# A change to a kernel

A Trainium2 kernel in raw Bass. Each change is traced through the code before it is run; then its result is given, and at the end why.

## The inputs

From the reference program:

~~~python
D_MODEL = 1024
BATCH = 1
SEQ = 256
DEPTH = 1
HEAD_DIM = 64
BLOCK = 128
DIL_PATTERNS = ((128, 1), (512, 4), (2048, 16))
N_DIL_GROUPS = 3
DIL_HEADS_PER_GROUP = 8
DIL_HEADS = N_DIL_GROUPS * DIL_HEADS_PER_GROUP
DIL_WIDTH = DIL_HEADS * HEAD_DIM
DIL_MERGED = DIL_HEADS_PER_GROUP * HEAD_DIM
SWA_WINDOW = 128
SWA_Q_HEADS = 16
SWA_KV_HEADS = 2
SWA_Q_WIDTH = SWA_Q_HEADS * HEAD_DIM
SWA_KV_WIDTH = SWA_KV_HEADS * HEAD_DIM
IN_WIDTHS = (DIL_WIDTH, DIL_WIDTH, DIL_WIDTH, SWA_Q_WIDTH, SWA_KV_WIDTH, SWA_KV_WIDTH, D_MODEL, D_MODEL)
IN_WIDTH = sum(IN_WIDTHS)
MOE_GROUPS = 4
EXPERTS_PER_GROUP = 8
N_EXPERTS = MOE_GROUPS * EXPERTS_PER_GROUP
TOP_K = 2
D_EXPERT = 512
RMS_EPS = 1e-6
DEPTH_2 = 2
N_EVEN = (DEPTH_2 + 1) // 2
N_ODD = DEPTH_2 // 2
POOL_DIM = D_MODEL // 2
POOL_WINDOWS = (2, 4, 8, 16)
N_POOL_GROUPS = len(POOL_WINDOWS)
POOL_GROUP_DIM = POOL_DIM // N_POOL_GROUPS
MLA_HEADS = 8
QK_NOPE_DIM = 64
QK_ROPE_DIM = 32
QK_DIM = QK_NOPE_DIM + QK_ROPE_DIM
def setup_inputs(seed=0):
    out = dict(first_inputs(seed))
    for name, value in second_inputs(seed + 1).items():
        if name != "x":
            out[name + "_2"] = value
    return out
def setup_inputs(seed=0):
    import zlib
    import numpy as np
    out = dict(_drawn_inputs(seed))
    spreads = {}
    factors = {'b_group': 5.099,
     'b_router': 3.162,
     'ev_norm_2': 4.15,
     'ev_pool_scale_2': 4.615,
     'ev_q_norm_2': 8.0,
     'ev_kv_norm_2': 8.0,
     'od_norm_2': 6.097,
     'od_b_rgate_2': 8.0,
     'od_b_igate_2': 8.0,
     'xa_norm_x_2': 8.0,
     'xa_norm_mem_2': 8.0,
     'ffn_norm_2': 3.079,
     'final_norm_2': 2.782}
    for name, (base, spread) in spreads.items():
        noise = np.random.default_rng([zlib.crc32(name.encode()), seed]).standard_normal(out[name].shape)
        drawn = base * np.exp(spread * noise) if base else spread * noise
        out[name] = __import__('jax').numpy.asarray(drawn.astype(out[name].dtype))
    for name, factor in factors.items():
        out[name] = (out[name] * factor).astype(out[name].dtype)
    return out
~~~

## The kernel

This version passes the check below. Parts that the changes do not touch are left out, as marked.

~~~python
from contextlib import ExitStack
from itertools import product
import numpy as np
import concourse.bass as bass
from concourse import mybir
F32 = mybir.dt.float32
F32R = mybir.dt.float32r
I32 = mybir.dt.int32
ALU = mybir.AluOpType
ACT = mybir.ActivationFunctionType
AX = mybir.AxisListType
P = 128
T = 256
D = 1024
DC = D // P
HD = 64
GROUPS = ((128, 1), (512, 4), (2048, 16))
DIL_HEADS = 8
SWA_HEADS = 16
SWA_WINDOW = 128
# ... lines 21 to 27 stand in the diff
PASSES = TILES + TWICE
FEW = (PAIRS_OUT - 1) // (SLOTS // 2)
def passes(m):
    return (2 * m, 2 * m + 1) if m < TWICE else (m + TWICE,)
D_FF = 2816
MLA_H, NOPE, ROPE, QK = 8, 64, 32, 96
XA_H, XA_HD = 4, 256
EPS = 1e-6
# ... lines 36 to 41 stand in the diff
_at = 0
for _n, _c in (("g_mix", 8), ("g_ffn", 8), ("g_final", 8), ("ev_norm", 8), ("pool_scale", 4), ("q_norm", 2),
               ("kv_norm", 1), ("od_norm", 8), ("conv_w", 32), ("conv_b", 8), ("b_r", 8), ("b_i", 8), ("lam", 8),
# ... lines 45 to 48 left out
def shape_constants():
# ... lines 50 to 53 left out
    for window, dil in GROUPS:
        ok = (back >= 0) & (back <= (window // dil) * dil) & (back % dil == 0)
        pats.append(np.where(ok, back, 1e30))
    pats.append(np.where((back >= 0) & (back <= SWA_WINDOW - 1), back, 1e30))
# ... lines 58 to 81 left out
def build(nc, t, out):
    with ExitStack() as ctx:
        def sb(name, shape, dt=F32):
            return ctx.enter_context(nc.sbuf_tensor(name, shape, dt))
        def sem(name):
            return ctx.enter_context(nc.semaphore(name))
        arena_at = -(-nc.sbuf_base // 32) * 32
        arena = sb("arena", [P, 62 * T])
        def over(name, at, shape, dt):
            return nc.alloc_sbuf_tensor_at(name, shape, dt, offset=arena_at + 4 * at)
        raw = [sb(f"raw{i}", [P, UNIT]) for i in range(RAW)]
        whi = [sb(f"whi{i}", [P, UNIT], F32R) for i in range(HL)]
        wlo = [sb(f"wlo{i}", [P, UNIT], F32R) for i in range(HL)]
# ... lines 95 to 102 left out
        rows = sb("rows", [P, SWA_HEADS + N_GRP + N_EXP])
# ... lines 104 to 106 left out
        ps = ctx.enter_context(nc.psum_tensor("ps", [P, 8, 512], F32))
# ... lines 108 to 118 left out
        def area(at, *shape):
            n = int(np.prod(shape))
            v = arena[:, at:at + n]
            if len(shape) == 2:
                v = v.rearrange("p (a b) -> p a b", a=shape[0])
            elif len(shape) == 3:
                v = v.rearrange("p (a b c) -> p a b c", a=shape[0], b=shape[1])
            return v
# ... lines 127 to 134 left out
        route = area(50 * T, PAIRS_OUT + P + N_EXP + 1)
        row_no, before = route[:, 0:PAIRS_OUT], route[:, PAIRS_OUT:PAIRS_OUT + P]
        exp_no = route[:, PAIRS_OUT + P:PAIRS_OUT + P + N_EXP]
        place = route[0:N_EXP, PAIRS_OUT + P + N_EXP:]
# ... lines 139 to 152 left out
        table_i = area(58 * T + 720, PASSES + N_EXP).bitcast(I32)
        start_i, order_i = table_i[:, 0:PASSES], table_i[:, PASSES:]
# ... lines 155 to 162 stand in the diff
        got_h = [xh[:, 4 * b:4 * b + 4, :].rearrange("p a t -> p (a t)").rearrange("p (k s) -> p k s", k=DC)
                 for b in range(2)]
        got_l = [xl[:, 4 * b:4 * b + 4, :].rearrange("p a t -> p (a t)").rearrange("p (k s) -> p k s", k=DC)
# ... lines 166 to 176 left out
        xb = over("xb", 33 * T, [P, DC, 2, T], F32R)
# ... lines 178 to 182 left out
        early_h = over("early_h", 16 * T, [P, DC, T], F32R)
        early_l = over("early_l", 24 * T, [P, DC, T], F32R)
# ... lines 185 to 187 left out
        put = c2[:, T + QK:T + 3 * QK].rearrange("p (a b) -> p a b", a=2)
        freq = c2[:, T + 3 * QK:T + 3 * QK + 2]
# ... lines 190 to 203 stand in the diff
        dve_step = sem("dve_step")
        silu_done, hid_ready, ah_ready, al_ready = (sem("silu_done"), sem("hid_ready"),
                                                                sem("ah_ready"), sem("al_ready"))
        att_scored, att_biased, att_max, att_exp, att_probs = (sem("att_scored"), sem("att_biased"), sem("att_max"),
                                                               sem("att_exp"), sem("att_probs"))
        third_scored = sem("third_scored")
        att_turned, att_pt, att_mixed, att_out = sem("att_turned"), sem("att_pt"), sem("att_mixed"), sem("att_out")
        def sems(names):
            return [sem(n) for n in names.split()]
# ... lines 213 to 217 left out
        rows_chosen, gath_mm, gath_h, gath_l, tails_set, starts_there, win_h, win_l = sems(
            "rows_chosen gath_mm gath_h gath_l tails_set starts_there win_h win_l")
        store_go = sem("store_go")
        r_silu, r_hid, r_hid_mm, r_hid_h, r_hid_l, r_y, y_stored, y_scaled, y_summed, y_turned = sems(
            "r_silu r_hid r_hid_mm r_hid_h r_hid_l r_y y_stored y_scaled y_summed y_turned")
        y_landed = [sem(f"y_landed{a}") for a in range(4)]
        x_summed, sums_there = sem("x_summed"), sem("sums_there")
# ... lines 225 to 236 left out
        pool_step = sem("pool_step")
        mem_again = sem("mem_again")
        lam_abs, lam_exp, lam_scale, lru_half, lru_r, lru_i, lru_x, lru_a, lru_kept, lru_t, lru_t_max, lru_root = sems(
            "lam_abs lam_exp lam_scale lru_half lru_r lru_i lru_x lru_a lru_kept lru_t lru_t_max lru_root")
        left_out, right_out = sem("left_out"), sem("right_out")
        gain_landed, ident_there = sem("gain_landed"), sem("ident_there")
        fin_squared, fin_mean, fin_root, fin_col, fin_gained = sems("fin_squared fin_mean fin_root fin_col fin_gained")
        units = []
        def kview(w):
            return w.rearrange("(k p) n -> p k n", p=P)
        def cut(w, kc, step, n=None):
# ... lines 248 to 272 left out
        moe = len(units)
# ... lines 274 to 295 left out
        units.append((kview(t["ev_w_q_up_2"][0]), 2, 768))
        memory_weights(5)
        u_kvup = len(units)
        units.append((kview(t["ev_w_kv_up_2"][0]), 1, 1024))
        memory_weights(6)
        u_pool = len(units)
        units.append((t["ev_pool_w_2"][0].rearrange("g p n -> p g n"), 4, P))
# ... lines 303 to 308 left out
        for w in ("od_w_rgate_2", "od_w_igate_2"):
            units.append((t[w][0].rearrange("h (k p) n -> p (h k) n", p=P), DC, 256))
        u_kv.append([u_early])
        for a in range(1, 8):
            u_kv[1].append(len(units))
            units.append((kv_second[:, :, a * 256:a * 256 + 256], DC, 256))
        u_odo = cut(t["od_w_out_2"][0], DC, 256)
# ... lines 316 to 321 stand in the diff
            return units[u][1] * units[u][2] if units[u] else UNIT
        def score_bank(step, g):
            if step["kind"] == "dil":
# ... lines 325 to 327 left out
                elif g == 2:
                    bank, at = 1, step["head"] * T
            else:
                bank, at = g, step["qt"] * T if step["kind"] == "swa" else 0
# ... lines 332 to 339 stand in the diff
            if kind == "dil":
                sl = slopes(24)
                for pair, qt, head in product(range(DIL_HEADS // 2), range(2), range(2)):
# ... lines 343 to 345 left out
                        for g in range(3):
                            c = 4 * g + hh // 2
                            sc.append([(qd[lo:lo + HD, c, qt * P:qt * P + P], kd[lo:lo + HD, c, 0:nk])])
                            bi.append((g, float(sl[8 * g + hh]) * 8.0))
                            for kt in range(qt + 1):
                                pv.append((vd[:, kt, (8 * g + hh) * HD:(8 * g + hh + 1) * HD], g, kt))
                        steps.append(dict(nk=nk, qt=qt, scores=sc, bias=bi, merged=True, sink=None, scale=0.125,
                                          kind=kind, head=head, pv=[(lo, 0, pv)], last=hh % 2 == 1 and qt == 1,
                                          y=[qd[:, hh // 2, :]]))
            elif kind == "swa":
# ... lines 356 to 411 left out
        S = [scr[:, b * 768:(b + 1) * 768].rearrange("p (g k) -> p g k", g=3) for b in range(3)]
# ... lines 413 to 419 left out
        lc_h, lc_l = over("lc_h", 41 * T, [P, 4, T], F32R), over("lc_l", 45 * T, [P, 4, T], F32R)
        og_h, og_l = over("og_h", 54 * T, [P, DC, T], F32R), over("og_l", 25 * T, [P, DC, T], F32R)
# ... lines 422 to 427 left out
        @block.sync
        def _(sp):
# ... lines 430 to 448 stand in the diff
                with sp.Fori(0, (n - 1) // 2) as i:
                    load(p0 + 2, g(i, 1), i=i)
# ... lines 451 to 465 left out
            def expert(j, i=None):
                at = order_i[0:1, j:j + 1] if i is None else order_i[0:1, bass.ds(i * LOOP + j, 1)]
                return sp.value_load(at, min_val=0, max_val=N_EXP - 1)
            def load_experts(p0):
                sp.wait_ge(starts_there, 1)
# ... lines 471 to 505 left out
            while u < len(units):
# ... lines 507 to 513 left out
                else:
                    if u == u_ev[0]:
                        sp.wait_ge(y_stored, 16 * PASSES)
                    elif u == u_ev[1]:
                        for a in range(4):
                            sp.wait_ge(y_landed[a], 16)
                    load(u, units[u][0])
                    u += 1
                if u == RAW:
                    sp.dma_start(c1[:], t["const1"]).then_inc(consts_landed, 16)
                    sp.dma_start(rows[:, 0:16], t["sinks"].partition_broadcast(P)).then_inc(consts_landed, 16)
                    sp.dma_start(rows[:, 16:52], t["b_route"].partition_broadcast(P)).then_inc(consts_landed, 16)
            for tt in range(2):
                for half, done in ((0, left_out), (1, right_out)):
                    sp.wait_ge(done, tt + 1)
                    sp.dma_start(out[tt * P:tt * P + P, 512 * half:512 * half + 512],
                                 y_fin[:, tt, half, :]).then_inc(out_landed, 16)
            sp.wait_ge(out_landed, 64)
        @block.tensor
        def _(pe):
            st = dict(lin=0, sq=0, step=0, xl=0, y=0, fresh=False, third=0)
            def high_in(u, i=None, step=6):
                pe.wait_ge(hi_ready, (0 if i is None else i * step) + u + 1)
            def low_in(u, i=None, step=6):
                pe.wait_ge(lo_ready, (0 if i is None else i * step) + u + 1)
# ... lines 539 to 574 left out
            def feature_unit(u, hsrc=None, lsrc=None, half=None, bank=None):
                hsrc, lsrc = hsrc or xh, lsrc or xl
                _, kc, n = units[u]
# ... lines 578 to 597 left out
            def fourth_unit(u, part):
                _, kc, n = units[u]
# ... lines 600 to 609 left out
            def token_unit(u, part=None, parts=1):
                _, kc, n = units[u]
# ... lines 612 to 653 left out
            def opening(o, u, h, l, both=False, bank=5):
                kc, n = (units[u][1], units[u][2]) if units[u] else (DC, T)
# ... lines 656 to 788 left out
            def gated(p0, n, trio):
# ... lines 790 to 830 left out
                def x_by_rows():
                    pe.wait_ge(ident_there, 1)
                    split_in()
                    for tt in range(2):
                        for c in range(DC):
                            o = ps[:, 2 * tt + c // 4, (c % 4) * P:(c % 4) * P + P]
                            rows = slice(tt * P, tt * P + P)
# ... lines 838 to 888 left out
                    down(p0 + 3 * at + 1, at - 1, trio + at)
                    at += 1
# ... lines 891 to 904 stand in the diff
                    wh, wl = wview(whi, u, 4, 512), wview(wlo, u, 4, 512)
                    four = slice(4 * part, 4 * part + 4)
# ... lines 907 to 913 stand in the diff
                            pe.wait_ge(win_h, add + s - 1)
                            pe.wait_ge(win_l, add + s - 1)
                            if m < HEAVY:
                                pe.wait_ge(r_silu, s - 1)
                        h, l = rows[s]
                        o = ps[:, s % 2 + 2 * up, :]
                        for k in range(4):
                            nc.tensor.matmul(o, h[:, k, :], wh[:, k, :], start=part == 0 and k == 0, stop=False)
                            if m < HEAVY:
                                nc.tensor.matmul(o, l[:, k, :], wh[:, k, :], start=False, stop=False)
                    low_in(u, i, 6 * LOOP)
                    for s in passes(m):
                        for k in range(4):
                            mm = nc.tensor.matmul(ps[:, s % 2 + 2 * up, :], rows[s][0][:, k, :], wl[:, k, :], start=False,
# ... lines 928 to 933 left out
                def turn_hidden(m, i=None):
                    add = 0 if i is None else i * LOOP
                    first = passes(m)[0]
                    if m >= HEAVY:
                        pe.wait_ge(pair_out, add + m - HEAVY + 1)
# ... lines 939 to 955 left out
                def down(half, u, m, i=None):
# ... lines 957 to 969 left out
                    if half == 0:
                        pe.wait_ge(r_hid_l if m < HEAVY else r_hid_h, add + last + 1)
# ... lines 972 to 995 left out
                for c in range(4):
                    gather(c, False)
                pe.wait_ge(xl_ready, st["xl"])
                for c in range(4):
                    gather(c, True)
# ... lines 1001 to 1014 stand in the diff
                    tile(m)
                with pe.Fori(0, (TILES - HEAVY - 3) // LOOP) as i:
                    for m in range(HEAVY + 1, HEAVY + 1 + LOOP):
                        tile(m, i)
                for m in range(HEAVY + 1 + (TILES - HEAVY - 3) // LOOP * LOOP, TILES):
                    tile(m)
                turn_hidden(TILES - 1)
                down(0, p0 + 6 * TILES - 2, TILES - 1)
                down(1, p0 + 6 * TILES - 1, TILES - 1)
            o = lin_bank()
            wh, wl = wview(whi, 0, DC, 256), wview(wlo, 0, DC, 256)
# ... lines 1026 to 1286 left out
            def evo_unit(u):
                wh, wl = wview(whi, u, DC, 256), wview(wlo, u, DC, 256)
                to = lin_bank()
                blocks = [[(wh[:, k, b * P:b * P + P], wl[:, k, b * P:b * P + P], *evo_in(k)) for k in range(DC)]
                          for b in range(2)]
                high_first([to[:, b, :] for b in range(2)], blocks, u).then_inc(unit_used, 1)
# ... lines 1293 to 1415 left out
            for a in range(2):
                u = u_rg + a
                weights_in(u)
                wh, wl = wview(whi, u, DC, 256), wview(wlo, u, DC, 256)
# ... lines 1420 to 1438 left out
            gated(ffn[1][0], ffn[1][1], trio0[1])
        @block.scalar
# ... lines 1441 to 1452 stand in the diff
                    st["hi"] += 1
            def split_high(src, dst, used=None):
# ... lines 1455 to 1459 left out
                nc.scalar.activation(dst, src, ACT.Copy).then_inc(xh_ready, 1)
# ... lines 1461 to 1466 left out
            def high_pair(a, gain, high):
                for c in (2 * a, 2 * a + 1):
                    last = nc.scalar.activation(high[:, c, :], x[:, c, :], ACT.Copy, scale=vcol(gain, c))
# ... lines 1470 to 1534 left out
            def copy_turned(s, step, PT):
# ... lines 1536 to 1542 left out
                if n > 4:
                    last = nc.scalar.activation(PT[s % 2][:, 4:n, :],
                                                ps[:, 3, 0:(n - 4) * P].rearrange("p (b q) -> p b q", q=P), ACT.Copy)
# ... lines 1546 to 1556 left out
            def attend_two(PT, weights, fill_out):
# ... lines 1558 to 1564 left out
                    copy_turned(s + 1, steps_a[s + 1], PT)
                    if s:
                        fill_out(s // 2 - 1)
# ... lines 1568 to 1581 stand in the diff
                    nc.scalar.activation(sil[s % 2], ps[:, s % 2, :], ACT.Silu).then_inc(r_silu, 1)
                def gate_out(u, s, i=None):
                    act.wait_ge(unit_used, (0 if i is None else i * (6 * LOOP)) + u)
                    nc.scalar.activation(sil[s % 2], ps[:, s % 2, :], ACT.Copy)
                def up_out(u, s, i=None):
                    act.wait_ge(unit_used, (0 if i is None else i * (6 * LOOP)) + u)
                    nc.scalar.activation(hid[s % 2], ps[:, 2 + s % 2, :], ACT.Copy).then_inc(pair_out, 1)
# ... lines 1589 to 1591 left out
                def y_there(u, m, i=None):
                    act.wait_ge(unit_used, (0 if i is None else i * (6 * LOOP)) + u)
                    first, w = passes(m)[0], P if m < HEAVY else SLOTS
                    for s in passes(m):
# ... lines 1596 to 1598 left out
                        nc.scalar.activation(y_out[s % 2][0:w, :], ps[0:w, at:at + 2, :].rearrange("p b n -> p (b n)"),
                                             ACT.Copy).then_inc(r_y, 1)
                def hidden_high(m, i=None):
                    add, first = 0 if i is None else i * LOOP, passes(m)[0]
                    if m >= HEAVY:
                        act.wait_ge(r_hid, add + first + 1)
                        nc.scalar.activation(hid_h[first % 2][:, :, 0:SLOTS],
                                             hid[first % 2][:, 0:256].rearrange("p (k s) -> p k s", k=4),
                                             ACT.Copy).then_inc(r_hid_h, 1)
                        return
                    for s in passes(m):
                        act.wait_ge(r_hid_mm, add + s + 1)
                        nc.scalar.activation(hid_h[s % 2], ps[:, 6 + s - first, :].rearrange("p (k s) -> p k s", k=4),
                                             ACT.Copy).then_inc(r_hid_h, 1)
                def tile_twice(m):
                    u = p0 + 6 * m - 2
                    ahead = passes(m + 1)
                    row = [row_start(s) for s in ahead]
# ... lines 1617 to 1631 left out
                def tile(m, i=None):
# ... lines 1633 to 1636 left out
                    if more:
                        row = row_start(s + 1, i)
# ... lines 1639 to 1643 left out
                    if m > HEAVY:
# ... lines 1645 to 1661 left out
                hi(p0)
                for c in range(4, DC):
# ... lines 1664 to 1671 stand in the diff
                hi(p0 + 3)
                hi(p0 + 4)
# ... lines 1674 to 1676 left out
                for m in range(1, HEAVY + 2):
                    tile(m)
                with act.Fori(0, (TILES - HEAVY - 4) // LOOP) as i:
                    for m in range(HEAVY + 2, HEAVY + 2 + LOOP):
                        tile(m, i)
                for m in range(HEAVY + 2 + (TILES - HEAVY - 4) // LOOP * LOOP, TILES):
                    tile(m)
                u = p0 + 6 * TILES
                def mem_high(a):
                    for c in (2 * a, 2 * a + 1):
                        last = nc.scalar.activation(xh[:, c, :], mem_first[:, c, :], ACT.Copy, scale=vcol("xa_m0", c))
                    last.then_inc(xh_ready, 1)
                    st["split"] += 1
                y_there(u - 2, TILES - 2)
# ... lines 1691 to 1704 left out
            def y_scale(tt):
                act.wait_ge(y_landed[2 * tt], 16)
                first = y_back[:, 2 * tt, :]
                nc.scalar.activation(first, first, ACT.Copy, scale=gates[:, tt, 0:1]).then_inc(y_scaled, 1)
            def gated(p0, n, trio):
# ... lines 1710 to 1712 left out
                def high(j, ready, used=None, i=None):
# ... lines 1714 to 1716 left out
                    nc.scalar.activation(ah[:, 2 * (j % 2):2 * (j % 2) + 2, :],
                                         hid[j % 2].rearrange("p (c t) -> p c t", c=2), ACT.Copy).then_inc(ah_ready, 1)
# ... lines 1719 to 1727 left out
                if trio:
                    act.wait_ge(unit_used, p0)
                    nc.scalar.activation(xh[:], x[:], ACT.Copy).then_inc(xh_ready, 1)
# ... lines 1731 to 1753 left out
            nc.scalar.activation(sm[:, 2, 23:24], ones[:, 0:1], ACT.Sqrt)
            act.wait_ge(vec_landed, 16)
# ... lines 1756 to 1762 stand in the diff
            for b in range(4):
                nc.scalar.activation(hbuf[:, 2 * b:2 * b + 2, :], x[:, 2 * b:2 * b + 2, :],
# ... lines 1765 to 1770 left out
            def tokens_out(n):
# ... lines 1772 to 1775 left out
                for tt in range(2):
                    last = nc.scalar.activation(vd[:, tt, (n - 12) * 256:(n - 11) * 256],
                                                ps[:, 6 + m % 2, tt * T:(tt + 1) * T], ACT.Copy, scale=rcol[:, tt:tt + 1])
# ... lines 1779 to 1843 left out
            nc.scalar.activation(k_early, ps[:, 4, :].rearrange("p (c t) -> p c t", c=2),
                                 ACT.Copy).then_inc(kswap_or_early_there, 1)
# ... lines 1846 to 1905 left out
            nc.scalar.activation(mq[0:QK, :, :], ps[0:QK, 0:4, :].rearrange("p b (c t) -> p (b c) t", c=2),
                                 ACT.Copy).then_inc(mq_there, 1)
# ... lines 1908 to 1910 left out
            nc.scalar.activation(mk[0:NOPE, :, :], ps[0:NOPE, 0:4, :].rearrange("p b (c t) -> p (b c) t", c=2),
                                 ACT.Copy).then_inc(mk_there, 1)
            act.wait_ge(pooled_there, 1)
            act.wait_ge(unit_used, u_kvup + 1)
            nc.scalar.activation(mv, ps[:, 4:6, :], ACT.Copy).then_inc(kv_out, 1)
# ... lines 1916 to 1934 left out
            def high_m(c):
                st["split"] += 1
                act.wait_ge(att_mixed, base + 2 * c + 2)
                nc.scalar.activation(ah[:, c, :], ps[:, 4 + c % 2, 0:T], ACT.Copy).then_inc(xh_ready, 1)
# ... lines 1939 to 1946 left out
            nc.scalar.activation(xh[:, 0:4, :], ypool, ACT.Copy).then_inc(xh_ready, 1)
# ... lines 1948 to 1959 left out
            def cross(l):
# ... lines 1961 to 1968 left out
                def out_high(h):
                    act.wait_ge(att_mixed, base + 2 * h + 2)
                    nc.scalar.activation(xh[:, 2 * h:2 * h + 2, :], ps[:, 4 + h % 2, :].rearrange("p (c t) -> p c t", c=2),
                                         ACT.Copy).then_inc(xh_ready, 1)
# ... lines 1973 to 2063 left out
            def fin_right(tt):
                act.wait_ge(fin_col, tt + 1)
                act.wait_ge(fin_gained, 2 * tt + 2)
                nc.scalar.activation(y_fin[:, tt, 1, :], y_fin[:, tt, 1, :], ACT.Copy,
# ... lines 2068 to 2077 left out
        def _(dve):
            st = dict(lo=0, lin=0, step=0, split=0, norm=0, chain=0, y=0, sums=0, top=moe)
# ... lines 2080 to 2083 left out
                dve.wait_ge(dve_step, st["chain"])
            def lo(u, i=None, step=6):
                dve.wait_ge(hi_ready, (0 if i is None else i * step) + (u + 1))
# ... lines 2087 to 2093 stand in the diff
                    lo(st["lo"])
                    st["lo"] += 1
            def split_low(src, high, low, used=None):
# ... lines 2097 to 2100 left out
                v.tensor_tensor(low, src, high.bitcast(F32), ALU.subtract).then_inc(xl_ready, 1)
            def low_pair(a, gain, high, low):
                st["split"] += 1
                dve.wait_ge(xh_ready, st["split"])
                for c in (2 * a, 2 * a + 1):
                    last = v.scalar_tensor_tensor(out=low[:, c, :], in0=x[:, c, :], scalar=vcol(gain, c),
                                                  in1=high[:, c, :].bitcast(F32), op0=ALU.mult, op1=ALU.subtract)
                last.then_inc(xl_ready, 1)
            def split_lows(src, used=None, high=None, low=None):
                for k in range(0, DC, 2):
                    split_low(src[:, k:k + 2, :], (high or xh)[:, k:k + 2, :], (low or xl)[:, k:k + 2, :], used)
# ... lines 2112 to 2117 left out
            def norm(src, c, width, gain, dst=None, squared=False, done=None, at=0, bank=5, between=None,
# ... lines 2119 to 2125 left out
                to = hbuf if dst is None else dst
                high, low = parts or (xh, xl)
# ... lines 2128 to 2138 left out
            def root(width, to, bank=5, col=0):
# ... lines 2140 to 2142 left out
                v.reciprocal(to, to).then_inc(ms_ready, 1)
# ... lines 2144 to 2287 left out
            def attend_two(y_of, between):
# ... lines 2289 to 2304 left out
                out(n - 1)
                dve.wait_ge(att_out, st["y"])
# ... lines 2307 to 2322 stand in the diff
                def hidden_turned(s, i=None):
                    dve.wait_ge(r_silu, (0 if i is None else i * LOOP) + s + 1)
                    v.tensor_tensor(hid[s % 2][:, 0:256], ps[:, 6, 256:512], sil[s % 2][:, 0:256],
                                    ALU.mult).then_inc(r_hid, 1)
                def hidden_low(m, i=None):
                    add, first = 0 if i is None else i * LOOP, passes(m)[0]
                    if m >= HEAVY:
                        dve.wait_ge(r_hid_h, add + first + 1)
                        v.tensor_tensor(hid_l[first % 2][:, :, 0:SLOTS],
                                        hid[first % 2][:, 0:256].rearrange("p (k s) -> p k s", k=4),
                                        hid_h[first % 2][:, :, 0:SLOTS].bitcast(F32), ALU.subtract).then_inc(r_hid_l, 1)
                        return
                    for s in passes(m):
                        dve.wait_ge(r_hid_h, add + s + 1)
                        v.tensor_tensor(hid_l[s % 2], ps[:, 6 + s - first, :].rearrange("p (k s) -> p k s", k=4),
                                        hid_h[s % 2].bitcast(F32), ALU.subtract).then_inc(r_hid_l, 1)
                def tile_twice(m):
                    u = p0 + 6 * m - 2
                    ahead = passes(m + 1)
                    row = [row_start(s) for s in ahead]
# ... lines 2343 to 2348 left out
                    window(ahead[0], m + 1, row[0])
# ... lines 2350 to 2352 left out
                    for s, r in zip(ahead[1:], row[1:]):
                        window(s, m + 1, r)
                    lo(u + 6)
                    lo(u + 7)
                def tile(m, i=None):
# ... lines 2358 to 2360 left out
                    more = m < TILES - 1
                    if more:
                        row = row_start(s + 1, i)
                    lo(u + 2, i, 6 * LOOP)
                    if m > HEAVY:
                        hidden_turned(s - 1, i)
                    lo(u + 3, i, 6 * LOOP)
                    lo(u + 4, i, 6 * LOOP)
# ... lines 2369 to 2375 stand in the diff
                    lo(u + 6, i, 6 * LOOP)
                    if more:
# ... lines 2378 to 2380 left out
                lo(p0)
                lo(p0 + 1)
# ... lines 2383 to 2390 stand in the diff
                lo(p0 + 4)
                dve.wait_ge(first_done, 1)
# ... lines 2393 to 2396 left out
                for m in range(1, HEAVY + 2):
                    tile(m)
                with dve.Fori(0, (TILES - HEAVY - 4) // LOOP) as i:
                    for m in range(HEAVY + 2, HEAVY + 2 + LOOP):
                        tile(m, i)
                for m in range(HEAVY + 2 + (TILES - HEAVY - 4) // LOOP * LOOP, TILES):
                    tile(m)
                u = p0 + 6 * TILES
                def mem_low(a):
                    st["split"] += 1
                    dve.wait_ge(xh_ready, st["split"])
                    for c in (2 * a, 2 * a + 1):
                        last = v.scalar_tensor_tensor(out=xl[:, c, :], in0=mem_first[:, c, :], scalar=vcol("xa_m0", c),
                                                      in1=xh[:, c, :].bitcast(F32), op0=ALU.mult, op1=ALU.subtract)
# ... lines 2411 to 2430 left out
            def softplus():
                lam = vec[:, VECS["lam"][0]:VECS["lam"][0] + 8]
                row = lambda k: lsm[:, k, :]
                link(v.tensor_scalar(row(5), lam, -1.0, None, ALU.mult))
                v.tensor_tensor(row(0), row(5), lam, ALU.max).then_inc(lam_abs, 1)
# ... lines 2436 to 2448 left out
                v.tensor_scalar(row(7), row(4), LRU_C / 2, None, ALU.mult).then_inc(lam_scale, 1)
# ... lines 2450 to 2452 left out
            def gated(p0, n, trio, gain=None):
# ... lines 2454 to 2482 left out
                def low(j, g, used=None, i=None):
# ... lines 2484 to 2486 left out
                    v.tensor_tensor(al[:, 2 * (j % 2):2 * (j % 2) + 2, :],
                                    hid[j % 2].rearrange("p (c t) -> p c t", c=2),
                                    ah[:, 2 * (j % 2):2 * (j % 2) + 2, :].bitcast(F32),
                                    ALU.subtract).then_inc(al_ready, 1)
# ... lines 2491 to 2531 left out
            for q in range(4):
# ... lines 2533 to 2535 left out
                else:
                    dve.wait_ge(hi_ready, 1)
                cols = slice(512 * q, 512 * q + 512)
                v.tensor_tensor(wlo[0][:, cols], raw[0][:, cols], whi[0][:, cols].bitcast(F32),
                                ALU.subtract).then_inc(first_or_early_lo if q < 3 else lo_ready, 1)
# ... lines 2541 to 2668 left out
            v.tensor_tensor(col(4, 4), gl, wide(0, 4), ALU.subtract).then_inc(route_grp, 1)
# ... lines 2670 to 2680 left out
            v.tensor_tensor(col(23), col(22), col(20), ALU.subtract).then_inc(route_two, 1)
# ... lines 2682 to 2702 left out
            row = table_f[0:1, :]
# ... lines 2704 to 2709 left out
            v.tensor_copy(table_i[0:1, :], row).then_inc(starts_there, 1)
            v.tensor_tensor(both, ident[:, 0:SLOTS], ident[:, SLOTS:], ALU.add).then_inc(both_set, 1)
# ... lines 2712 to 2735 left out
            def fold(to, done):
                link(v.tensor_tensor(to[:, 0:4, :], to[:, 0:4, :], to[:, 4:8, :], ALU.add))
                link(v.tensor_tensor(to[:, 0:2, :], to[:, 0:2, :], to[:, 2:4, :], ALU.add))
                v.tensor_tensor(to[:, 0, :], to[:, 0, :], to[:, 1, :], ALU.add).then_inc(done, 1)
# ... lines 2740 to 2848 left out
            def low_m(c):
                st["split"] += 1
                dve.wait_ge(xh_ready, st["split"])
                v.tensor_tensor(al[:, c, :], ps[:, 4 + c % 2, 0:T], ah[:, c, :].bitcast(F32),
                                ALU.subtract).then_inc(xl_ready, 1)
# ... lines 2854 to 2870 left out
            def cross(l):
# ... lines 2872 to 2881 left out
                def out_low(h):
# ... lines 2883 to 2885 left out
                    v.tensor_tensor(xl[:, two, :], ps[:, 4 + h % 2, :].rearrange("p (c t) -> p c t", c=2),
                                    xh[:, two, :].bitcast(F32), ALU.subtract).then_inc(xl_ready, 1)
# ... lines 2888 to 3005 left out
        def _(pool):
# ... lines 3007 to 3015 left out
                pool.wait_ge(pool_step, st["step"])
            g = nc.gpsimd
# ... lines 3018 to 3025 stand in the diff
                return min(P, PAIRS_OUT // (m + 1) - part * P)
            def store(s, n):
                row = row_start(s)
# ... lines 3029 to 3033 left out
                pool.dma_start(compact[bass.ds(row, n), :], y_out[s % 2][0:n, :]).then_inc(y_stored, 16)
            pool.wait_ge(starts_there, 1)
            for m in range(TILES):
# ... lines 3037 to 3043 stand in the diff
            for tt in range(2):
                for k in range(2):
                    pool.indirect_dma_start(y_back[:, 2 * tt + k, :], None, compact[0:PAIRS_OUT, :],
                                            bass.IndirectOffsetOnAxis(rows_i[:, tt, k:k + 1], 0)).then_inc(y_landed[2 * tt + k], 16)
# ... lines 3048 to 3058 left out
            for dst, quarter in ((a1, 0.0), (a0, 0.25)):
                link(g.tensor_scalar(n, dst, float(1 / (2 * np.pi)), quarter, ALU.mult, ALU.add))
                link(g.tensor_scalar(n, n, magic, None, ALU.add))
                link(g.tensor_scalar(n, n, magic, None, ALU.subtract))
# ... lines 3063 to 3126 left out
~~~

## The check

Each version is built for the chip and then run in the instruction-level simulator with its race detector on. The run must end, and the outputs must be finite and agree with the reference within bounds. A version can fail by a data race, a semaphore race, a deadlock, NaN or inf, wrong values, a read of memory that it has not written, or a refusal by the build. The simulator fills memory that was never written with NaN and refuses most reads of bytes that still belong to an earlier tile.

## Change 1, to the kernel above

~~~diff
--- before.py
+++ after.py
@@ -21,7 +21,7 @@
 N_EXP, N_GRP, D_EXP = 32, 4, 512
 TILES = N_EXP
 PAIRS_OUT = 2 * T
-LOOP = 2
+LOOP = 4
 SLOTS = 64
 TWICE = (PAIRS_OUT - 1) // P
 HEAVY = (PAIRS_OUT - 1) // SLOTS
@@ -36,6 +36,7 @@
 LRU_C = 8.0
 FAR = -1e30
 RAW = 6
+DEEP = 8
 HL = 3
 UNIT = 2048
 VECS = {}
@@ -155,8 +156,10 @@
         both = area(58 * T + 960, SLOTS)
         zeros = area(60 * T + 320, P)
         WIDE = PAIRS_OUT + P
-        xc_h = over("xc_h", 0, [P, DC, WIDE], F32R)
-        xc_l = over("xc_l", 20 * T, [P, DC, WIDE], F32R)
+        xc = over("xc", 0, [P, DC, WIDE], F32)
+        first_h = over("first_h", 20 * T, [P, DC, 2 * P], F32R)
+        first_l = over("first_l", 28 * T, [P, DC, 2 * P], F32R)
+        raw += [area((20 + 8 * b) * T, UNIT) for b in range(DEEP - RAW)]
         chosen_rows = over("chosen_rows", 44 * T, [P, 2, PAIRS_OUT], F32R)
         y_out = [area(40 * T, D), area(54 * T, D)]
         y_back = area(24 * T, 4, D)
@@ -190,14 +193,14 @@
         icnt = c2[:, T + 3 * QK + 2:].rearrange("p (g t) -> p g t", g=4)
         posf = area(53 * T, T)
         mem_rstd = area(52 * T, T)
-        raw_landed = [sem(f"raw_landed{i}") for i in range(RAW)]
+        first_or_deep_landed = [sem(f"first_or_deep_landed{q}") for q in range(4)]
+        raw_landed = [sem(f"raw_landed{i}") for i in range(RAW)] + first_or_deep_landed[0:DEEP - RAW]
         hi_ready, lo_ready, unit_used = sem("hi_ready"), sem("lo_ready"), sem("unit_used")
         lin_evac = [sem("lin_evac0"), sem("lin_evac1")]
         x_landed = [sem(f"x_landed{b}") for b in range(4)]
         consts_landed, second_landed = sem("consts_landed"), sem("second_landed")
         vec_landed, out_landed, x_again = sem("vec_landed"), sem("out_landed"), sem("x_again")
         ones_set, first_squared = sem("ones_set"), sem("first_squared")
-        first_landed = [sem(f"first_landed{q}") for q in range(4)]
         first_or_early_hi, first_or_early_lo = sem("first_or_early_hi"), sem("first_or_early_lo")
         sq_ready, ss_ready, ms_ready, rstd_ready = sem("sq_ready"), sem("ss_ready"), sem("ms_ready"), sem("rstd_ready")
         h_ready, xh_ready, xl_ready = sem("h_ready"), sem("xh_ready"), sem("xl_ready")
@@ -316,6 +319,16 @@
         u_xa.append(second_attention(1))
         ffn.append(gated_ffn(1))
         trio0 = [0, ffn[0][1]]
+        deep_from, deep_to = moe + 12, moe + 6 * TILES
+        slot, landings, taken_by = [], [], []
+        uses, last_user = [0] * RAW + [1] * (DEEP - RAW), [None] * DEEP
+        for u in range(len(units)):
+            a = (u - deep_from) % DEEP if deep_from <= u < deep_to else None
+            slot.append(u % RAW if a is None else (deep_from + a) % RAW if a < RAW else a)
+            taken_by.append(last_user[slot[u]])
+            last_user[slot[u]] = u
+            uses[slot[u]] += u > 0
+            landings.append(16 * uses[slot[u]])
         def wview(buf, u, kc, n):
             return buf[u % HL][:, 0:kc * n].rearrange("p (k n) -> p k n", k=kc)
         def usize(u):
@@ -332,8 +345,8 @@
                 if step["kind"] in ("xa", "mla"):
                     bank, at = step["qt"], g * step["nk"]
             return ps[:, bank, at:at + step["nk"]]
-        def gather_bank(c, low):
-            return c if low else 4 + c % 4
+        def gather_bank(c):
+            return 4 + c if c < 4 else 2 + (c - 4)
         compact = nc.dram_tensor("compact_y", (WIDE, D), F32, kind="Internal").ap()
         def attention(kind, l=0):
             steps = []
@@ -430,19 +443,21 @@
             sp.dma_start(vec[:, 0:NV], t["vecs"]).then_inc(vec_landed, 16)
             def load(u, src, i=None, step=6):
                 if i is not None:
-                    sp.wait_ge(lo_ready, i * step + (u - RAW + 1))
+                    sp.wait_ge(lo_ready, i * step + taken_by[u] + 1)
+                elif taken_by[u] is not None:
+                    sp.wait_ge(lo_ready, taken_by[u] + 1)
                 elif u >= RAW:
-                    sp.wait_ge(lo_ready, u - RAW + 1)
+                    sp.wait_ge(lo_ready, deep_from)
                 kc, n = src.shape[1], src.shape[2]
                 if i is None and u == 0:
                     for q in range(4):
                         sp.dma_start(x[:, 2 * q:2 * q + 2, :],
                                      kview(t["xT"])[:, 2 * q:2 * q + 2, :]).then_inc(x_landed[q], 16)
                         sp.dma_start(raw[0][:, 512 * q:512 * q + 512].rearrange("p (k n) -> p k n", k=2),
-                                     src[:, 2 * q:2 * q + 2, :]).then_inc(first_landed[q], 16)
+                                     src[:, 2 * q:2 * q + 2, :]).then_inc(first_or_deep_landed[q], 16)
                     return
-                sp.dma_start(raw[u % RAW][:, 0:kc * n].rearrange("p (k n) -> p k n", k=kc),
-                             src).then_inc(raw_landed[u % RAW], 16)
+                sp.dma_start(raw[slot[u]][:, 0:kc * n].rearrange("p (k n) -> p k n", k=kc),
+                             src).then_inc(raw_landed[slot[u]], 16)
             def load_gated(p0, n, g, uu, d):
                 load(p0, g(0, 0))
                 load(p0 + 1, uu(0, 0))
@@ -891,14 +906,16 @@
                 down(p0 + 3 * n - 1, n - 1, trio + n, last=True)
             def experts(p0):
                 def gather(c, low):
-                    o = ps[:, gather_bank(c, low), :]
-                    if c >= 4 and not low:
-                        pe.wait_ge(gath_h, c - 3)
+                    o = ps[:, gather_bank(c), :]
+                    if c >= 6 and not low:
+                        pe.wait_ge(gath_h, (2, 3)[c - 6])
+                        pe.wait_ge(gath_l, (1, 3)[c - 6])
                     src = tok_l if low else tok_h
                     for tt in range(2):
-                        mm = nc.tensor.matmul(o, src[:, tt, c * P:c * P + P], chosen_rows[:, tt, :], start=tt == 0,
-                                              stop=tt == 1)
-                    mm.then_inc(gath_mm, 1)
+                        mm = nc.tensor.matmul(o, src[:, tt, c * P:c * P + P], chosen_rows[:, tt, :],
+                                              start=tt == 0 and not low, stop=tt == 1 and low)
+                    if low:
+                        mm.then_inc(gath_mm, 1)
                 def unit(u, m, up, part, i=None):
                     add = 0 if i is None else i * LOOP
                     high_in(u, i, 6 * LOOP)
@@ -907,7 +924,7 @@
                     rows = {}
                     for s in passes(m):
                         if m == 0:
-                            rows[s] = xc_h[:, :, s * P:s * P + P][:, four, :], xc_l[:, :, s * P:s * P + P][:, four, :]
+                            rows[s] = first_h[:, four, s * P:s * P + P], first_l[:, four, s * P:s * P + P]
                         else:
                             rows[s] = got_h[s % 2][:, four, :], got_l[s % 2][:, four, :]
                         if m and not up and not part:
@@ -1001,14 +1018,14 @@
                 pe.wait_ge(starts_there, 1)
                 for c in range(4, 8):
                     gather(c, False)
-                pe.wait_ge(gath_l, 4)
+                    gather(c, True)
+                pe.wait_ge(gath_l, 6)
                 pe.wait_ge(both_set, 1)
                 unit(p0, 0, 0, 0)
-                pe.wait_ge(gath_h, 8)
-                for c in range(4, 8):
-                    gather(c, True)
+                pe.wait_ge(gath_h, 9)
+                pe.wait_ge(gath_l, 9)
                 unit(p0 + 1, 0, 1, 0)
-                pe.wait_ge(gath_l, 8)
+                pe.wait_ge(gath_l, 12)
                 unit(p0 + 2, 0, 0, 1)
                 unit(p0 + 3, 0, 1, 1)
                 for m in range(1, HEAVY + 1):
@@ -1441,12 +1458,12 @@
         def _(act):
             st = dict(hi=0, lin=0, step=0, split=0, want=0, norm=0, sums=0, top=moe)
             def hi(u, i=None, step=6):
-                act.wait_ge(raw_landed[u % RAW],
-                            (0 if i is None else i * (step // 6 * 16)) + 16 * (u // RAW + (u % RAW > 0)))
+                act.wait_ge(raw_landed[slot[u]],
+                            (0 if i is None else i * (16 * step // (RAW if step == 6 else DEEP))) + landings[u])
                 if i is not None or u >= HL:
                     act.wait_ge(unit_used, (0 if i is None else i * step) + (u - HL + 1))
                 n = usize(u)
-                nc.scalar.activation(whi[u % HL][:, 0:n], raw[u % RAW][:, 0:n], ACT.Copy).then_inc(hi_ready, 1)
+                nc.scalar.activation(whi[u % HL][:, 0:n], raw[slot[u]][:, 0:n], ACT.Copy).then_inc(hi_ready, 1)
             def ahead(u):
                 while st["hi"] < min(u + HL, st["top"]):
                     hi(st["hi"])
@@ -1568,14 +1585,16 @@
                 st["step"] += n
             def experts(p0):
                 def gathered(c):
-                    act.wait_ge(gath_mm, c + 1 if c < 4 else c + 5)
-                    nc.scalar.activation(xc_h[:, c, 0:PAIRS_OUT], ps[:, gather_bank(c, False), :], ACT.Copy).then_inc(gath_h, 1)
+                    act.wait_ge(gath_mm, c + 1)
+                    nc.scalar.activation(first_h[:, c, :], ps[:, gather_bank(c), 0:2 * P], ACT.Copy).then_inc(gath_h, 1)
+                    if c % 2 == 0:
+                        nc.scalar.activation(xc[:, c, 0:PAIRS_OUT], ps[:, gather_bank(c), :], ACT.Copy).then_inc(gath_h, 1)
                 def row_start(m, i=None):
                     at = start_i[0:1, m:m + 1] if i is None else start_i[0:1, bass.ds(i * LOOP + m, 1)]
                     return act.value_load(at, min_val=0, max_val=PAIRS_OUT)
                 def window(s, m, row):
                     w = P if m < HEAVY else SLOTS
-                    nc.scalar.activation(got_h[s % 2][:, :, 0:w], xc_h[:, :, bass.ds(row, w)],
+                    nc.scalar.activation(got_h[s % 2][:, :, 0:w], xc[:, :, bass.ds(row, w)],
                                          ACT.Copy).then_inc(win_h, 1)
                 def silu(u, s):
                     act.wait_ge(unit_used, u)
@@ -1664,8 +1683,9 @@
                     gathered(c)
                 hi(p0 + 1)
                 hi(p0 + 2)
-                act.wait_ge(gath_h, 8)
-                act.wait_ge(tails_set, 2)
+                act.wait_ge(gath_h, 12)
+                act.wait_ge(gath_l, 12)
+                act.wait_ge(tails_set, 1)
                 act.wait_ge(starts_there, 1)
                 for s in passes(1):
                     window(s, 1, row_start(s))
@@ -1756,7 +1776,7 @@
             for q in range(4):
                 act.wait_ge(x_landed[q], 16)
                 high_pair(q, "g_mix", xh)
-                act.wait_ge(first_landed[q], 16)
+                act.wait_ge(first_or_deep_landed[q], 16)
                 nc.scalar.activation(whi[0][:, 512 * q:512 * q + 512], raw[0][:, 512 * q:512 * q + 512],
                                      ACT.Copy).then_inc(first_or_early_hi if q < 3 else hi_ready, 1)
             st["split"] += 4
@@ -2087,7 +2107,7 @@
                 if i is not None or u >= HL:
                     dve.wait_ge(unit_used, (0 if i is None else i * step) + (u - HL + 1))
                 n = usize(u)
-                v.tensor_tensor(wlo[u % HL][:, 0:n], raw[u % RAW][:, 0:n], whi[u % HL][:, 0:n].bitcast(F32),
+                v.tensor_tensor(wlo[u % HL][:, 0:n], raw[slot[u]][:, 0:n], whi[u % HL][:, 0:n].bitcast(F32),
                                 ALU.subtract).then_inc(lo_ready, 1)
             def ahead(u):
                 while st["lo"] < min(u + HL, st["top"]):
@@ -2307,16 +2327,20 @@
                 st["step"] += n
             def experts(p0):
                 def gathered(c):
-                    dve.wait_ge(gath_mm, c + 5 if c < 4 else c + 9)
-                    v.tensor_copy(xc_l[:, c, 0:PAIRS_OUT], ps[:, gather_bank(c, True), :]).then_inc(gath_l, 1)
+                    dve.wait_ge(gath_h, c + 2 + c // 2)
+                    v.tensor_tensor(first_l[:, c, :], ps[:, gather_bank(c), 0:2 * P], first_h[:, c, :].bitcast(F32),
+                                    ALU.subtract).then_inc(gath_l, 1)
+                    if c % 2 == 1:
+                        v.tensor_copy(xc[:, c, 0:PAIRS_OUT], ps[:, gather_bank(c), :]).then_inc(gath_l, 1)
                 def row_start(m, i=None):
                     at = start_i[0:1, m:m + 1] if i is None else start_i[0:1, bass.ds(i * LOOP + m, 1)]
                     return dve.value_load(at, min_val=0, max_val=PAIRS_OUT)
-                def window(s, m, row):
-                    if m < HEAVY:
-                        v.tensor_copy(got_l[s % 2], xc_l[:, :, bass.ds(row, P)]).then_inc(win_l, 1)
-                    else:
-                        v.tensor_copy(got_h[s % 2][:, :, SLOTS:], xc_l[:, :, bass.ds(row, SLOTS)]).then_inc(win_l, 1)
+                def window(s, m, row, i=None):
+                    w = P if m < HEAVY else SLOTS
+                    dve.wait_ge(win_h, (0 if i is None else i * LOOP) + s - 1)
+                    to = got_l[s % 2] if m < HEAVY else got_h[s % 2][:, :, SLOTS:]
+                    v.tensor_tensor(to, xc[:, :, bass.ds(row, w)], got_h[s % 2][:, :, 0:w].bitcast(F32),
+                                    ALU.subtract).then_inc(win_l, 1)
                 def hidden(s):
                     dve.wait_ge(r_silu, s + 1)
                     v.tensor_tensor(hid[s % 2], ps[:, 2 + s % 2, :], sil[s % 2], ALU.mult).then_inc(r_hid, 1)
@@ -2369,7 +2393,7 @@
                     hidden_low(m - 1, i)
                     lo(u + 5, i, 6 * LOOP)
                     if more:
-                        window(s + 1, m + 1, row)
+                        window(s + 1, m + 1, row, i)
                     if m < HEAVY:
                         dve.wait_ge(unit_used, u + 4)
                         hidden(s)
@@ -2383,8 +2407,9 @@
                 for c in range(4, DC):
                     gathered(c)
                 lo(p0 + 2)
-                dve.wait_ge(gath_l, 8)
-                dve.wait_ge(tails_set, 2)
+                dve.wait_ge(gath_l, 12)
+                dve.wait_ge(gath_h, 12)
+                dve.wait_ge(tails_set, 1)
                 for s in passes(1):
                     window(s, 1, row_start(s))
                 lo(p0 + 3)
@@ -3018,8 +3043,7 @@
             pool.wait_ge(gath_mm, 2)
             link(g.memset(zeros, 0.0))
             wide_zeros = zeros.unsqueeze(1).broadcast_to([P, DC, P])
-            g.tensor_copy(xc_h[:, :, PAIRS_OUT:], wide_zeros).then_inc(tails_set, 1)
-            g.tensor_copy(xc_l[:, :, PAIRS_OUT:], wide_zeros).then_inc(tails_set, 1)
+            g.tensor_copy(xc[:, :, PAIRS_OUT:], wide_zeros).then_inc(tails_set, 1)
             def row_start(s):
                 return pool.value_load(start_i[0:1, s:s + 1], min_val=0, max_val=PAIRS_OUT)
             def rows_of(m, part):
@@ -3037,7 +3061,7 @@
                 for part, s in enumerate(passes(m)):
                     store(s, rows_of(m, part))
                 if m == TWICE:
-                    pool.wait_ge(gath_mm, 16)
+                    pool.wait_ge(gath_mm, 8)
                     pool.dma_start(mem_first, kview(t["memT"])).then_inc(mem_landed, 16)
                     pool.dma_start(posf.bitcast(I32), t["positions_2"].partition_broadcast(P)).then_inc(second_landed, 16)
             pool.wait_ge(y_stored, 16 * PASSES)
~~~

### Trace

1. The diff, hunk by hunk.
- `LOOP` 2 to 4; `DEEP = 8`.
- `xc` (F32) replaces `xc_h`/`xc_l`; new `first_h` at 20T, `first_l` at 28T; `raw[6]`, `raw[7]` at 20T and 28T.
- `first_or_deep_landed[0:2]` also serve as `raw_landed[6:8]`.
- Tables `slot`, `landings`, `taken_by`; `gather_bank(c)`.
- SP `load`: waits and slot.
- PE `gather`: high and low accumulate in one bank; new `gath_h`/`gath_l` waits; `first_h`/`first_l` for m = 0.
- ACT `hi`, `gathered`, `window`, waits.
- DVE `lo`, `gathered`, `window` (subtract, wait on `win_h`), waits.
- Pool: one tail copy, `gath_mm` 8.

2. Constants. PAIRS_OUT = 512, TWICE = 3, HEAVY = 7, TILES = 32. `deep_from = moe + 12`, `deep_to = moe + 192`: 180 deep units. One loop trip is `6 * LOOP` = 24 units, 3 uses of each of 8 slots. `16 * 24 // 8` = 48 matches; for step 6, `16 * 6 // 6` = 16 as before. Outside the deep range `landings[u]` is 16 times the uses with u > 0, the old formula. Slots 6 and 7 start at 1 use for the prologue's 16, so their first deep landing is 32. The counts agree.

3. Slots. With r = `deep_from % 6`, a = 0..5 gives slots r..r+5 mod 6. The deep range ends at a = 179 % 8 = 3. `deep_to % 6` = r, so the first unit afterwards takes slot r, last used by a = 176, and `taken_by` holds that user. `lo_ready >= taken_by + 1` implies the ACT read too, since `lo` waits `hi_ready >= u + 1`. Each slot has one DMA in flight per semaphore. The PE loop runs (32-7-3)//4 = 5 trips over m = 8..27, then 28..31; ACT and DVE run 21//4 = 5 trips over m = 9..28, then 29..31. All lie in the deep range, and 24 units or 4 passes keep `u % HL`, the slot and `s % 2` periodic. The SP loop bounds in `load_experts` are left out.

4. Is `first_h`/`first_l` free when `raw[6]`, `raw[7]` land? Each is 8 × 256 = 2048 elements = 8T, the same bytes as the raw slots. The first use has `taken_by` None and waits `lo_ready >= deep_from`. That means `lo(moe + 11)` finished, which waited `unit_used >= moe + 9`, past units p0..p0+3 that read `first_*`. `y_back` at 24T..40T is filled after `y_stored` reaches `16 * PASSES`, after the last expert unit has been consumed. The wait on `deep_from` closes the overlap.

5. Counts of the gather semaphores. `gath_mm` rises once per c, to 8. `gath_h` after `first_h[c]`: c=0 gives 1 (xc 2), c=1 gives 3, c=2 gives 4 (xc 5), c=3 gives 6, c=4 gives 7 (8), c=5 gives 9, c=6 gives 10 (11), c=7 gives 12. DVE waits `c + 2 + c // 2` = 2, 3, 5, 6, 8, 9, 11, 12, in each case the last ACT read of that bank, so ACT and DVE never share a bank. `gath_l` after each c: 1, 3, 4, 6, 7, 9, 10, 12. Totals of 12 match the waits. Pool's `gath_mm >= 8` is reachable.

6. Banks. c = 0..3 use banks 4, 5, 6, 7. `2 + (c - 4)` gives banks 2, 3, 4, 5 for c = 4..7. c=6 reuses bank 4 after `gath_h >= 2`, `gath_l >= 1`; c=7 reuses bank 5 after 3 and 3. Those are the readers of c=0 and c=1. Each group has one `start` in its own bank, and the low pass accumulates onto it.

7. Unit p0 (up 0, part 0) writes `ps[:, s % 2 + 2 * up, :]` for s in `passes(0)` = (0, 1): banks 0, 1. It reads `first_*[0:4]` after `gath_l >= 6`. Unit p0+1 writes banks 2, 3, holders of c=4, 5, after 9 and 9, exactly their last readers. Unit p0+2 reads chunks 4..7 after `gath_l >= 12`, which implies `gath_h >= 12`. Banks 4 and 5 are drained by then. No collision on PSUM here.

8. Early writes into the arena. Does anything still read 0..36T when `gathered(0)` writes? The old ACT wrote `xc_h[:, 0]` at `gath_mm >= 1`, after the high gather of c=0 only, and DVE wrote `xc_l` at 20T from `gath_mm >= 5`. Now `gath_mm` = 1 comes after four high gathers and the low gather of c=0, the old count 5. Every write into 0..20T and 20T..36T therefore starts no earlier than a write into the same ranges did. The chunk layout differs: `first_l[0]` at 28T is written at old count 5, where `xc_l` reached 28T only with c=3 (27.5T..), old count 8. The places of `tok_h`, `tok_l` are left out. They are read through the last gather while `xc_l[0:4]` (20T..30T) was being written, so they lie outside 20T..30T. For 30T..36T: `first_l[c]` sits at (28+c)T, and c=2 and c=3 can be written before the last gather ends, while old `xc_l[4..7]` were written after `gath_mm` 13..16. An overlap of `tok_l` there cannot be shown from the printed lines.

9. Pool tails. `pool.wait_ge(gath_mm, 2)` is unchanged in value and now later in time. The tail columns 512..640 of `xc` are written once, `tails_set` reaches 1, and both readers wait for 1. Columns 0..512 come from ACT (even c) and DVE (odd c); both engines wait `gath_h` 12 and `gath_l` 12, own semaphore included.

10. DVE `window`. It reads `got_h[s % 2][:, :, 0:w]` after `win_h >= s - 1 + add`. Windows begin at `passes(1)` = (2, 3): s=2 waits 1, s=3 waits 2, the same count PE uses in `pe.wait_ge(win_h, add + s - 1)`. In the loop m=9: s = 12, window 13, wait 12 + 4i. Can ACT's window block on DVE? ACT's printed waits before it are `raw_landed`, `unit_used` and the hidden semaphores; `hidden_low(m - 1)` and `lo(u + 5)` precede the DVE window, while `lo(u + 6)` follows it. The ACT order in `tile` is left out. Overwrite of `got_h[s % 2]` by window s+2: PE consumed pass s only after `win_l >= s - 1`, which orders the DVE read first. For m ≥ 7 it writes columns 64..128 and reads 0..64, disjoint. Both SBUF inputs start at partition 0.

11. Values. PSUM holds high plus low through a one-hot `chosen_rows`, an fp32 sum; `xc` keeps it in F32, ACT rounds to F32R, DVE subtracts and writes F32R, as in `split_low`. `first_l` uses one PSUM input only. The split reproduces the earlier precision.

12. Space and semaphores. No new SBUF space; the extra slots lie in the arena up to 36T, below `y_out` at 40T. Four semaphores are renamed, none added. `xc` and `raw[6:8]` are plain F32, and the F32R matmuls read only F32R names written under those names.

13. Weighing. Every printed count closes: landings, bank reuse, windows, tails. The riskiest new access is the DMA into `raw[6]`/`raw[7]` over `first_h`/`first_l`, closed by `sp.wait_ge(lo_ready, deep_from)`. Possible but unshown are an overlap of `first_l` with an unprinted buffer and the SP loop under LOOP 4. The version is expected to pass.

Verdict before the run: it passes the check (chance of passing: 77 in 100).

### Result

The version passed the check.

## Why change 1 passed

A near version failed with a data race:

~~~text
PsumBankConflict: PSUM bank conflict (core 0): DVE READ(ps) and the earlier Activation READ(ps) both use PSUM bank 4, partitions 0-31, and nothing orders them: the earlier instruction is Activation instruction #251 and engine DVE is only synchronized with Activation instructions through #250.
Prior Instruction I-10469 : ACT Activation out=[dt.float32@xc_49_set:[[5120, 128], [1, 512]]] in=[dt.float32@ps_set+2048:[[4096, 128], [1, 512]], 0, 1, 0] func=ActivationFunctionType.Copy  update:S[gath_h]++1
[cut]
~~~

From that version to this one:

~~~diff
--- before.py
+++ after.py
@@ -2328,5 +2328,5 @@
             def experts(p0):
                 def gathered(c):
-                    dve.wait_ge(gath_h, c + 1 + (c + 1) // 2)
+                    dve.wait_ge(gath_h, c + 2 + c // 2)
                     v.tensor_tensor(first_l[:, c, :], ps[:, gather_bank(c), 0:2 * P], first_h[:, c, :].bitcast(F32),
                                     ALU.subtract).then_inc(gath_l, 1)
~~~

The easiest place to break is the evacuation of the gather banks, because the change makes ACT and DVE read the same bank `ps[:, gather_bank(c), :]`. The Trainium skill ("PSUM — Partial Sum Buffer") states that two engines on one bank and quadrant at once collide, read against read included. So DVE must wait for ACT's last read of the bank, not only for `first_h[:, c, :]`.

For even c, ACT reads twice and raises `gath_h` twice: c=0 gives 1 and 2, c=2 gives 4 and 5, c=4 gives 7 and 8, c=6 gives 10 and 11. `dve.wait_ge(gath_h, c + 2 + c // 2)` asks for 2, 3, 5, 6, 8, 9, 11, 12, the last ACT read each time.

The near version's `c + 1 + (c + 1) // 2` asks for 1, 3, 4, 6, 7, 9, 10, 12, one short for even c. At c=0, `gather_bank(0)` is bank 4, and DVE starts after the copy into `first_h` while the copy into `xc` is unordered. The message names that copy: I-10469, output `xc_49_set` with 512 columns, input at offset 2048 = 4 × 512, Activation #251 against a synchronization through #250. The message and the skill page agree. A run on the chip: not run.

The trace in hindsight. Step 5 decided it: it listed the `gath_h` values and found the DVE wait at the last ACT read of each bank, the line the near version got wrong. One clause of step 2 is false: `landings[u]` equals the old formula only before `deep_from`. After `deep_to` it is lower, because slots 0 to 5 take 22 or 23 of the 180 deep units instead of 30 each. The table counts the real uses, so the waits still match the landings. Step 13 ranked the DMA into `raw[6]`/`raw[7]` as the riskiest access, while the near version broke at the gather banks.

Step 3 left the SP loop in `load_experts` open, step 8 left the places of `tok_h` and `tok_l` open, and step 10 rested on the left-out ACT order in `tile`. The free state of `raw[6]` and `raw[7]` against unprinted buffers in step 4 also rested on left-out lines. The pass settles these for the simulator's run: no overlap, race or deadlock was reported there.

To carry over. When a change makes ScalarE and VectorE evacuate the same PSUM bank, list the semaphore value after each read and check that the second engine waits for the first engine's last read of that bank, not only for the tile it consumes. Recount separately for indices where the first engine reads twice.
